# A change to a kernel

A Trainium2 kernel in raw Bass. Each change is traced through the code before it is run; then its result is given, and at the end why.

## The inputs

From the reference program:

~~~python
D_MODEL = 1024
BATCH = 1
SEQ = 512
DEPTH = 2
MIX_WIDTH = D_MODEL
MLA_WIDTH = D_MODEL // 2
SGU_WIDTH = D_MODEL // 4
POOL_WIDTH = D_MODEL // 4
MLA_HEADS = 4
V_HEAD = MLA_WIDTH // MLA_HEADS
QK_NOPE = 64
QK_ROPE = 32
QK_HEAD = QK_NOPE + QK_ROPE
Q_LORA = D_MODEL // 4
KV_LORA = D_MODEL // 8
ROPE_THETA = 10000.0
Q_BLOCK = 128
SGU_HEADS = 4
SGU_HEAD_DIM = SGU_WIDTH // SGU_HEADS
CHUNK = 128
POOL_WINDOWS = (2, 4, 8, 16)
POOL_GROUPS = len(POOL_WINDOWS)
POOL_GROUP_DIM = POOL_WIDTH // POOL_GROUPS
IN_WIDTH = Q_LORA + KV_LORA + QK_ROPE + 2 * SGU_WIDTH + POOL_WIDTH
FFN_HIDDEN = -(-8 * D_MODEL // (3 * 256)) * 256
EPS = 1e-6
HG_HEADS = 4
HG_HEAD_DIM = 128
HG_DIM = HG_HEADS * HG_HEAD_DIM
GLA_HEADS = 4
GLA_DK = 64
GLA_DV = 128
GLA_KDIM = GLA_HEADS * GLA_DK
GLA_VDIM = GLA_HEADS * GLA_DV
GLA_RANK = 16
GLA_TAU = 16.0
LA_CHUNK = 64
NSA_HEADS = 8
NSA_KV_GROUPS = 2
NSA_REP = NSA_HEADS // NSA_KV_GROUPS
NSA_DH = 64
NSA_DIM = NSA_HEADS * NSA_DH
SLC_BLK = 64
def setup_inputs(seed=0):
    out = dict(first_inputs(seed))
    for name, value in second_inputs(seed + 1).items():
        if name != "x":
            out[name + "_2"] = value
    return out
def setup_inputs(seed=0):
    import zlib
    import numpy as np
    out = dict(_drawn_inputs(seed))
    spreads = {}
    factors = {'g_mix_norm': 3.57,
     'g_q_lat': 8.0,
     'g_kv_lat': 4.229,
     'g_q_head': 7.56,
     'g_k_head': 8.0,
     'g_sgu_v': 26.944,
     'b_spatial': 8.0,
     'g_out_mla': 6.026,
     'g_out_sgu': 8.0,
     'g_out_pool': 8.0,
     'g_ffn_norm': 6.457,
     'norm1_g_2': 4.216,
     'hg_lb_2': 8.0,
     'hg_norm_g_2': 44.994,
     'gla_b_2': 4.319,
     'gla_norm_g_2': 43.733,
     'cmp_pos_k_2': 157.688,
     'cmp_pos_v_2': 123.098,
     'cmp_w1_k_2': 10.016,
     'cmp_w2_k_2': 9.751,
     'norm2_g_2': 19.251,
     'final_norm_g_2': 25.788,
     'cmp_w1_v_2': 2.724}
    for name, (base, spread) in spreads.items():
        noise = np.random.default_rng([zlib.crc32(name.encode()), seed]).standard_normal(out[name].shape)
        drawn = base * np.exp(spread * noise) if base else spread * noise
        out[name] = __import__('jax').numpy.asarray(drawn.astype(out[name].dtype))
    for name, factor in factors.items():
        out[name] = (out[name] * factor).astype(out[name].dtype)
    return out
~~~

## The kernel

This version passes the check below. Parts that the changes do not touch are left out, as marked.

~~~python
import math
from contextlib import ExitStack
import numpy as np
import concourse.bass as bass
from concourse import mybir
F32 = mybir.dt.float32
F32R = mybir.dt.float32r
I32 = mybir.dt.int32
U32 = mybir.dt.uint32
ACT = mybir.ActivationFunctionType
ALU = mybir.AluOpType
AX_X = mybir.AxisListType.X
P = 128
T = 512
NT = T // P
D = 1024
ND = D // P
# ... lines 18 to 33 left out
def columns(spec):
    out, at = {}, 0
    for name, n in spec:
        out[name] = slice(at, at + n)
        at += n
    return out, at
CONST, NCONST = columns([
    ("ident", P), ("levels", 7 * P), ("ones", P), ("negdiag", P), ("rot2", P), ("rot1", P), ("ind", 12), ("causalT", P),
    ("cos2", T), ("sin2", T), ("negcmp", NT * NCMP), ("invcount", 32), ("invwin", 2),
    ("invfreq", 1), ("eps", 1), ("eps96", 1), ("validcmp", NT), ("lb", 8)])
COLUMNS = slice(CONST["invcount"].start, NCONST)
# ... lines 45 to 51 stand in the diff
NPAR = max(NPAR1, NPAR2)
class Signal:
    def __init__(self, sem, per, start=0):
        self.sem, self.per, self.start = sem, per, start
    def __call__(self, n, k):
        return self.sem, n * self.per + (self.start + k)
def build(nc, xT, pos, wstream, params, const, outT):
    ctx = ExitStack()
    with ctx:
        def sb(name, shape, dt=F32):
            return ctx.enter_context(nc.sbuf_tensor(name, shape, dt))
        def signal(name, per, start=0):
            return Signal(ctx.enter_context(nc.semaphore(name)), per, start)
# ... lines 65 to 69 left out
        par = sb("par", [P, NPAR])
# ... lines 71 to 90 left out
        bank = [ctx.enter_context(nc.psum_tensor(f"bank{i}", [P, T], F32)) for i in range(8)]
# ... lines 92 to 95 left out
        sg_std, sg_rstd = tok[:, 96:100], tok[:, 100:104]
# ... lines 97 to 101 left out
        def C(name, rows=slice(0, P)):
            return cst[rows, CONST[name]]
        def view(off, *dims):
            n = int(np.prod(dims))
            assert off + n <= MIX, (off, dims)
            a = arena[:, off:off + n]
            if len(dims) == 1:
                return a
            if len(dims) == 2:
                return a.rearrange("p (a b) -> p a b", a=dims[0])
            return a.rearrange("p (a b c) -> p a b c", a=dims[0], b=dims[1])
# ... lines 113 to 119 stand in the diff
            ("v", 13312, (NT, 256)), ("win_b", 14336, (T + 16,)), ("kvlat", 17424, (T,)), ("sqkr", 17936, (T,)),
            ("sqlat", W0, (3, T)), ("hsq", 20384, (5, T)), ("pin", 23968, (2, T + 16)),
            ("win_a", 25024, (T + 16,)), ("ta", 23968, (T,)), ("tb", 24480, (T,))]}
        aprobT = [view(14864 + 1280 * e, 1280) for e in range(2)]
        m1["cos"], m1["sin"] = rope1[:, 0, :], rope1[:, 1, :]
        low_part = arena[:, MIX + GAP:MIX + GAP + ND * T].rearrange("p (a b) -> p a b", a=ND)
        qx, kx, rope_t, amask, mixsq = low_part[:, 0:3], low_part[:, 3:6], low_part[:, 6], low_part[:, 7], low_part
        mix = h
        m2 = {}
        at = 0
# ... lines 130 to 141 left out
        nprob = [[view((W0, W0 + 2560, 2048)[i] + 1280 * e, 1280) for e in range(2)] for i in range(3)]
# ... lines 143 to 174 left out
        def rest_bank(j):
            return bank[(0, 1, 5, 0, 2, 4, 7, 2)[j]]
# ... lines 177 to 241 left out
        wo_r = signal("w_out_input_ready", ND)
# ... lines 243 to 267 left out
        sg_rs = signal("sgu_rstd", 1)
        sg_w = signal("sgu_weights_masked", 4)
        sg_v = signal("sgu_values_normed", NT)
        sg_mm = signal("sgu_mixed", 2)
        sg_z = signal("sgu_biased", 2)
# ... lines 273 to 277 left out
        pl_o = signal("pool_out", 2)
        mx_sq = signal("mix_squares", 4)
# ... lines 280 to 286 stand in the diff
        mx_n = signal("mix_normed", 4)
        wo_mm = signal("w_out_product", ND)
        at_z = signal("attention_mask_laid", 2)
        at_s = signal("attention_pair_scores", 8)
        at_m = signal("attention_pair_masked", 8)
# ... lines 292 to 299 stand in the diff
        ns_m = later(at_m, 32)
        ns_e = later(at_e, 32)
        ns_w = later(at_w, 16)
        ns_c = later(at_c, 8)
        ns_t = later(at_t, 64)
        ns_o = later(at_o, 64)
        ns_v = later(at_v, 8)
# ... lines 307 to 395 left out
        def diag4(s):
            off = W0 + 2048 * s
# ... lines 398 to 448 left out
        def _(sp):
# ... lines 450 to 452 left out
            def params_in(n):
                sp.dma_start(par[:, :], params[bass.ds(n, 1)].rearrange("a p n -> p (a n)")).then_inc(s_par.sem, 16)
# ... lines 455 to 505 left out
        def _(pe):
            def product(out, lhsT, rhs, start=True, stop=True):
                return pe.matmul(out, lhsT, rhs, start=start, stop=stop)
            ALL = slice(0, P)
            def token_sums(b, parts):
                for m in range(NT):
                    for i, (a, rows) in enumerate(parts):
                        last = product(b[:, m:m + 1], a[rows, m * P:m * P + P], C("ones", rows)[:, 0:1],
                                       i == 0, i == len(parts) - 1)
                return last
# ... lines 516 to 519 left out
            def norm_sum(n, parts):
                token_sums(bank[6], [(usq[:, j, :], ALL) for j in parts]).then_inc(n_ss.sem, 1)
# ... lines 522 to 555 left out
            def w_out(nf, l, split, hi, lo, order):
                for j in range(ND):
                    pe.wait_ge(*split(l, j + 1))
                    for n, k in enumerate(order):
                        if j == 0:
                            pe.wait_ge(*wo_r(nf, n + 1))
                        last = halves_product(out_bank(j)[:, :], j % 2, k, hi[k], lo[k], n == 0, n == ND - 1)
                    last.then_inc(wo_mm.sem, 1)
            def ffn(nf, norm_pass, nsq):
                def gate_up(g, r, it):
                    for w, (banks, used) in enumerate(((bank[0:3], gate_s), (bank[3:6], act_ready))):
# ... lines 567 to 577 left out
                        if first:
                            pe.wait_ge(*n_ac(norm_pass, ND - 2))
                            pe.wait_ge(*n_sq(norm_pass, ND))
                            token_sums(bank[7], [(nsq[:, 0, :], ALL), (nsq[:, ND - 1, :], ALL)]).then_inc(n_ss.sem, 1)
# ... lines 582 to 625 left out
            def mixer1(l):
# ... lines 627 to 629 left out
                def dense(g, s, blocks=range(ND)):
                    if 0 in blocks:
                        pe.wait_ge(*w1_split(l, s + 1 if g else 0))
                        z_wait(g)
                    for k in blocks:
                        if g == 0 and k == ND // 2:
                            pe.wait_ge(*w1_split(l, 1))
                        if g == 0:
                            pe.wait_ge(*u_ready(l, k + 1))
                        last = block_product(z_bank(g)[:, :], weights1(s), k, u_hi[k], u_lo[k], k == 0, k == ND - 1)
                    if ND - 1 in blocks:
                        last.then_inc(z_mm.sem, 1)
                def values(part):
                    pe.wait_ge(*w1_split(l, 5 + part))
                    if part == 0:
                        pe.wait_ge(*z_out(l, 3))
                    outs = [bank[1 + m // 2][:, (m % 2) * 256:(m % 2) * 256 + 256] for m in range(NT)]
                    token_tile(weights1(4 + part), range(4 * part, 4 * part + 4), 256, outs).then_inc(z_mm.sem, 1)
                def lat_sum(i):
                    blocks = ((0, 1), (2,))[i]
                    pe.wait_ge(*z_sq(l, blocks[-1] + 1))
                    token_sums(bank[3 + i], [(m1["sqlat"][:, c, :], ALL) for c in blocks]).then_inc(lat_ss.sem, 1)
                def lat_spread(i):
                    pe.wait_ge(*lat_rc(l, i + 1))
                    spread(bank[3 + i], four(lat_rstd, i)).then_inc(lat_rs.sem, 1)
                def head_sum(i):
                    pe.wait_ge(*hd_sq(l, (3, 5)[i]))
                    parts = ((0, 0), (1, 1), (2, 2)) if i == 0 else ((3, 0), (4, 1))
                    for m in range(NT):
                        for n, (c, ind) in enumerate(parts):
                            last = product(bank[6][:, 4 * m:4 * m + 4], m1["hsq"][:, c, m * P:m * P + P],
                                           C("ind")[:, 4 * ind:4 * ind + 4], n == 0, n == len(parts) - 1)
                    last.then_inc(hd_ss.sem, 1)
                def rotate(i):
                    pe.wait_ge(*hd_n(l, 3 * i + 3))
                    product(bank[(5, 3)[i]][:, :], C("rot1"), (qx, kx)[i][:, 2, :]).then_inc(hd_rot.sem, 1)
                dense(0, 0)
                dense(1, 1)
                dense(2, 2)
                pe.wait_ge(s_const, 16)
# ... lines 670 to 683 stand in the diff
                pe.wait_ge(*lat_n(l, 2))
                for i in range(3):
                    z_wait(6 + i)
                    for c in range(2):
                        at = c * 384 + i * P
                        last = product(bank[(6 + i) % 3][:, :], ring[:, 6 % RING, at:at + P], m1["qlat"][:, c, :],
# ... lines 690 to 723 left out
                dense(17, 8)
                def score_pair(w):
                    for t in range(NT):
# ... lines 727 to 733 left out
                            product(outs[e], qx[rows, w, t * P:t * P + P], kx[rows, w, 0:n], True, False)
                        for e in range(2):
# ... lines 736 to 768 stand in the diff
                pe.wait_ge(*hd_r(l, 2))
                pe.wait_ge(*pl_r(l, 2))
                def gated(b):
                    for hh in range(2):
                        hd = 2 * b + hh
                        for m in range(NT):
                            last = product(bank[4 + b][64 * hh:64 * hh + 64, m * P:m * P + P],
                                           m1["v"][:, m, hd * 64:hd * 64 + 64],
                                           par[:, PAR1["w_sp"]][:, hd * P:hd * P + P])
# ... lines 778 to 781 left out
                turn_pair(0, 0)
                pe.wait_ge(*at_m(l, 7))
                pe.wait_ge(*sg_v(l, NT))
                pe.wait_ge(*sg_w(l, 4))
                gated(0)
# ... lines 787 to 793 stand in the diff
                dense(18, 9, (0, 1))
# ... lines 795 to 807 stand in the diff
                pe.wait_ge(*sg_z(l, 2))
                mix_sum(0)
# ... lines 810 to 818 stand in the diff
                        last = block_product(b[:, :], weights1(10 + j), k, mix_hi[k], mix_lo[k],
# ... lines 820 to 832 stand in the diff
                        pe.wait_ge(*mx_c(l, 1))
                    else:
                        pe.wait_ge(*x_ready(2 * l + 1, j - 2))
                    out_part(j, 1, heads_bank(j)).then_inc(wo_a.sem, 1)
                    out_part(j, 0, rest_bank(j)).then_inc(wo_mm.sem, 1)
            def mixer2(l):
# ... lines 839 to 938 left out
                def rotation(i):
# ... lines 940 to 943 left out
                    product(rotation_bank(i)[:, :], C("rot2"), raw_block(i)).then_inc(rp_mm.sem, 1)
# ... lines 945 to 1045 left out
                def pair_turn(w, st):
# ... lines 1047 to 1050 left out
                    for e in range(2):
# ... lines 1052 to 1054 left out
                        for t in range(st, NT):
                            off = PS0[t] + st * P
# ... lines 1057 to 1059 left out
                def pair_pv(w, blocks):
# ... lines 1061 to 1068 left out
                    at = 128 * win + 64 * (j // 2)
# ... lines 1070 to 1176 left out
        def _(po):
# ... lines 1178 to 1206 left out
            def mixer2(l):
# ... lines 1208 to 1217 left out
                def split_merge(i):
# ... lines 1219 to 1222 left out
                    else:
                        po.wait_ge(*wo_mm(l + LAYERS, i - NMERGE - 1))
# ... lines 1225 to 1234 left out
            def ffn(l, nf, base, mix, per):
                def split(s, it=0):
# ... lines 1237 to 1239 left out
                    if s < 2:
                        po.wait_ge(*wo_mm(nf, ND - 1 + s))
# ... lines 1242 to 1276 left out
        def _(sc):
            def eps(rows, name="eps"):
                return C(name, rows)
            def std(out, b, scale, done, eps_name="eps"):
                sc.activation(out, b[:, 0:NT], ACT.Sqrt, bias=eps(ALL, eps_name), scale=scale).then_inc(done.sem, 1)
            ALL = slice(0, P)
            def front(n, nf, first=False):
                if not first:
                    sc.wait_ge(*s_par(nf, 16))
                for j in range(ND):
# ... lines 1287 to 1291 left out
                    if first and j == 4:
                        sc.dma_start(par[:, ND:NPAR], params[0, :, ND:NPAR]).then_inc(s_par.sem, 16)
                        sc.dma_start(cst[:, TABLES], const[:, TABLES]).then_inc(s_const, 16)
                    sc.activation(bank[j][:, :], x[:, j, :], ACT.Copy, scale=g)
                    sc.activation(u_hi[j], x[:, j, :], ACT.Copy, scale=g).then_inc(u_h.sem, 1)
# ... lines 1297 to 1301 left out
            def ffn(n, nf, gains, nsq):
                for j in range(ND):
                    sc.wait_ge(*x_ready(n, j + 1))
                    sc.activation(h_hi[:, j, :], x[:, j, :], ACT.Copy, scale=gains[:, j:j + 1]).then_inc(h_h.sem, 1)
# ... lines 1306 to 1309 left out
                sc.activation(rstd[:, 0, :], bank[6][:, :], ACT.Copy).then_inc(n_rp.sem, 1)
# ... lines 1311 to 1317 left out
            def mixer1(l):
# ... lines 1319 to 1321 left out
                def copy_z(g, dst, square=None, rows=ALL, done=None):
# ... lines 1323 to 1325 left out
                    sc.activation(dst, z_bank(g)[:, :], ACT.Copy).then_inc(z_out.sem, 1)
# ... lines 1327 to 1334 left out
                for b in range(2):
# ... lines 1336 to 1338 left out
                    sc.activation(m1["v"][:, 2 * b:2 * b + 2, :].rearrange("p a b -> p (a b)"), bank[1 + b][:, :],
                                  ACT.Copy).then_inc(z_out.sem, 1)
                sc.wait_ge(*sg_va(l, 1))
                sc.activation(sg_std, sg_std, ACT.Sqrt).then_inc(sg_sd.sem, 1)
                for c in range(3):
                    copy_z(6 + c, qx[:, c, :], m1["hsq"][:, c, :], done=hd_sq)
                for c in range(2):
                    copy_z(9 + c, kx[:, c, :], m1["hsq"][:, 3 + c, :], done=hd_sq)
                for m in range(2):
                    copy_z(11 + m, m1["V"][:, m, :])
                sc.wait_ge(*hd_ss(l, 1))
                sc.activation(hd_std[:, 0:16], bank[6][:, 0:16], ACT.Sqrt, bias=eps(ALL, "eps96")).then_inc(hd_sd.sem, 1)
                copy_z(13, m1["pin"][:, 0, 16:16 + T])
                sc.wait_ge(*hd_v(l, 1))
                sc.activation(hd_std[:, 16:32], hd_std[:, 16:32], ACT.Sqrt, bias=eps(ALL), scale=1 / QK1)\
                    .then_inc(hd_sd.sem, 1)
# ... lines 1355 to 1360 stand in the diff
                    for e in range(2):
                        c = 8 * w + 4 * e + t
                        p_ = nprob[w][e][:, PS0[t]:PS0[t] + (t + 1) * P]
# ... lines 1364 to 1376 stand in the diff
                def out_high(c):
                    sc.activation(mix_hi[c], bank[2 + c % 2][:, :], ACT.Copy, scale=par[:, PAR1["g_out"]][:, c:c + 1])\
                        .then_inc(wo_h.sem, 1)
# ... lines 1380 to 1383 left out
                copy_pair(0, 0)
                exp_pair(1, 2)
# ... lines 1386 to 1397 stand in the diff
                    sc.wait_ge(*pl_mm(l, b + 1))
                    sc.activation(mixsq[:, 6 + b, :], pool_bank(b)[:, :], ACT.Square, scale=col).then_inc(pl_q.sem, 1)
                    sc.activation(mix[:, 6 + b, :], pool_bank(b)[:, :], ACT.Copy, scale=col).then_inc(pl_o.sem, 1)
                for b in range(2):
# ... lines 1402 to 1414 stand in the diff
                sc.wait_ge(*mx_ss(l, 3))
                std(four(mx_std, 2), bank[5], 1 / 512, mx_sd)
                sc.wait_ge(*mx_rs(l, 3))
                sc.activation(rstd[:, 1, :], bank[5][:, :], ACT.Copy).then_inc(mx_c.sem, 1)
            def mixer2(l):
                def copy_out(key):
# ... lines 1421 to 1423 left out
                    if name in ("hi", "gv"):
                        sc.wait_ge(*y_mm(l, 4 if name == "hi" else 8))
                        src = bank[i + (0 if name == "hi" else 4)]
                        sc.activation(m2["hv" if name == "hi" else "gv"][:, i, :], src[:, :], ACT.Copy,
                                      scale=rstd4[:, i:i + 1]).then_inc(y_out.sem, 1)
# ... lines 1429 to 1443 left out
                    elif name == "gdec":
                        col = par[:, PAR2["gla_b"]][:, i:i + 1]
                        sc.activation(m2["gk"][:, i, :], b[:, :], ACT.Abs, bias=col).then_inc(gl_s.sem, 1)
# ... lines 1447 to 1458 left out
                def high(n, half):
# ... lines 1460 to 1465 left out
                    sc.activation(weights2(s)[0][:, c], ring[:, t % RING, c], ACT.Copy).then_inc(w2_a.sem, 1)
                def gate_copy(r):
                    sc.wait_ge(*mg_mm(l, r + 1))
                    sc.activation(m2["sig0"][:, r, :], bank[6 + r % 2][:, :], ACT.Copy).then_inc(mg_c.sem, 1)
                norm_std(2 * l + 4)
                for j in range(ND):
                    sc.wait_ge(*hn(l, j + 1))
                    sc.activation(h_hi[:, j, :], low_part[:, j, :], ACT.Copy).then_inc(hh_t.sem, 1)
# ... lines 1474 to 1479 left out
                for i in range(2):
                    sc.wait_ge(*gl_s(l, i + 1))
                    sc.activation(m2["gk"][:, i, :], m2["gk"][:, i, :], ACT.Exp, scale=-1.0).then_inc(gl_s.sem, 1)
# ... lines 1483 to 1485 left out
                for i in range(2):
                    sc.wait_ge(*gl_s(l, i + 3))
                    sc.activation(m2["gk"][:, i, :], m2["gk"][:, i, :], ACT.Ln, bias=1.0).then_inc(gl_s.sem, 1)
# ... lines 1489 to 1507 left out
                def out_sum(hd):
                    sc.wait_ge(*lo_ss(l, hd + 1))
                    sc.activation(four(lo_var, hd), pv_bank(hd)[:, 0:NT], ACT.Copy).then_inc(lo_o.sem, 1)
# ... lines 1511 to 1545 left out
                sc.activation(lo_std, lo_var, ACT.Sqrt, bias=eps(ALL), scale=1 / P).then_inc(lo_sd.sem, 1)
                def cmp_hidden(kv):
                    b = bank[5 - kv]
                    sc.wait_ge(*ch_mm(l, 2 * kv + 2))
                    sc.activation(small[:, 40 + kv:41 + kv], b[:, 2 * NCMP:2 * NCMP + 1], ACT.Copy).then_inc(ch_b.sem, 1)
                    sc.wait_ge(*ch_b(l, kv + 1))
                    sc.activation(m2["hid"][:, 62 * (1 - kv):62 * (1 - kv) + 62], b[:, 0:62], ACT.Gelu_apprx_tanh,
                                  bias=small[:, 40 + kv:41 + kv]).then_inc(ch_g.sem, 1)
# ... lines 1554 to 1556 left out
                def cmp_copy(hd):
                    sc.wait_ge(*cs_t(l, hd + 1))
                    rows = slice(32 * (hd % 4), 32 * (hd % 4) + NCMP)
                    sc.activation(m2["cmpT"][rows, hd // 4, :], bank[4 + hd % 2][0:NCMP, :], ACT.Copy).then_inc(cs_o.sem, 1)
# ... lines 1561 to 1566 left out
                sc.activation(m2["vc"], bank[5][:, 0:P], ACT.Copy).then_inc(cc_o.sem, 1)
# ... lines 1568 to 1664 left out
        def _(ve):
            def mul(out, a, b):
                return ve.tensor_tensor(out, a, b, ALU.mult)
            def add(out, a, b):
                return ve.tensor_tensor(out, a, b, ALU.add)
# ... lines 1670 to 1681 left out
            def w_out(n, nf, gains, nsq, joined=None):
                def low(j):
                    ve.wait_ge(*h_h(nf, j + 1))
                    ve.scalar_tensor_tensor(h_lo[:, j, :], x[:, j, :], gains[:, j:j + 1], h_hi[:, j, :].bitcast(F32),
                                            ALU.mult, ALU.subtract).then_inc(f_ready.sem, 1)
                    if 0 < j < ND - 1:
                        squares_added(n, nsq, bank[6], j)
                for j in range(ND):
                    if joined is not None:
                        joined(j)
                    else:
                        ve.wait_ge(*wo_mm(nf, j + 1))
                        add(x[:, j, :], x[:, j, :], out_bank(j)[:, :]).then_inc(x_ready.sem, 1)
# ... lines 1695 to 1697 left out
            def ffn(n, nf, last=False):
                ve.wait_ge(*n_sd(n, 1))
                inverse(n_rc)
                def hidden(g, r, it):
# ... lines 1702 to 1716 left out
                    ve.tensor_scalar(hi, sil[:, r, :], 1.0, None, ALU.mult).then_inc(act_h.sem, 1)
# ... lines 1718 to 1723 left out
                for j in range(ND):
                    ve.wait_ge(*down_out(nf, j + 1))
                    add(x[:, j, :], x[:, j, :], bank[j][:, :]).then_inc(x_ready.sem, 1)
# ... lines 1727 to 1734 left out
            def mixer1(l):
                def gain(name, j, rows=slice(0, P)):
                    return par[rows, PAR1[name]][:, j:j + 1]
                def normed(out, src, g, rs, sig):
                    ve.scalar_tensor_tensor(out, src, g, rs, ALU.mult, ALU.mult).then_inc(sig.sem, 1)
                ve.memset(amask[:, 0:3 * P], 0.0).then_inc(at_z.sem, 1)
                ve.tensor_copy(amask[:, 3 * P:4 * P], C("negdiag")).then_inc(at_z.sem, 1)
                ve.wait_ge(*s_par(l, 16))
                for hd in range(4):
                    w = par[:, PAR1["w_sp"]][:, hd * P:hd * P + P]
                    mul(w, w, C("causalT")).then_inc(sg_w.sem, 1)
                ve.wait_ge(*n_sd(2 * l, 1))
                ve.scalar_tensor_tensor(e4, std4, EPS, std4, ALU.mult, ALU.mult).then_inc(n_e.sem, 1)
# ... lines 1748 to 1751 left out
                def variance(out, ss, scale, done):
                    ve.scalar_tensor_tensor(out, ss, scale, e4, ALU.mult, ALU.add).then_inc(done.sem, 1)
# ... lines 1754 to 1790 left out
                add(hd_std[:, 16:32].rearrange(by_head, m=NT), bank[6][:, 0:16].rearrange(by_head, m=NT),
                    kr2.unsqueeze(2).broadcast_to([P, NT, HEADS1])).then_inc(hd_v.sem, 1)
# ... lines 1793 to 1795 left out
                mul(hd_rope.rearrange(by_head, m=NT), hd_rstd[:, 16:32].rearrange(by_head, m=NT),
                    rstd4.unsqueeze(2).broadcast_to([P, NT, HEADS1])).then_inc(hd_rr.sem, 1)
# ... lines 1798 to 1802 left out
                for c in range(3):
                    ve.wait_ge(*hd_rs(l, c + 4))
                    normed(kx[:, c, :], kx[:, c, :], gain(("g_kn", "g_kn", "g_kr")[c], 0), bank[(3, 4, 6)[c]][:, :], hd_n)
                def rope(i):
# ... lines 1807 to 1810 left out
                    mul(rope_t, bank[(5, 3)[i]][:, :], m1["sin"]).then_inc(hd_t.sem, 1)
                    mul(v, v, m1["cos"]).then_inc(hd_t.sem, 1)
                    ve.wait_ge(*hd_t(l, 2 * i + 2))
                    add(v, v, rope_t).then_inc(hd_r.sem, 1)
# ... lines 1815 to 1824 stand in the diff
                        ve.memset(small[:, 60 + t:61 + t], 0.0)
                        for e in range(2):
                            c = 8 * w + 4 * e + t
                            n = (t + 1) * P
                            last = ve.tensor_tensor_reduce(
                                nprob[w][e][:, PS0[t]:PS0[t] + n], bank[4 + 2 * (t % 2) + e][:, 0:n],
                                amask[:, 4 * P - n:4 * P], op0=ALU.add, op1=ALU.min, scale=-1.0, scalar=3e38,
# ... lines 1832 to 1864 left out
                def low_part_of(n):
                    c = n
                    ve.wait_ge(*wo_h(l, n + 1))
                    if c >= 4:
                        ve.tensor_tensor(mix_lo[c], mix[:, c, :], mix_hi[c].bitcast(F32), ALU.subtract)\
                            .then_inc(wo_r.sem, 1)
                    else:
                        ve.scalar_tensor_tensor(mix_lo[c], bank[2 + c % 2][:, :], gain("g_out", c),
                                                mix_hi[c].bitcast(F32), ALU.mult, ALU.subtract).then_inc(wo_r.sem, 1)
                ve.wait_ge(*at_z(l, 2))
                def gate_values(b):
                    ve.wait_ge(*sg_mm(l, b + 1))
# ... lines 1877 to 1884 stand in the diff
                mask_pair(1, (0, 1))
                scale_pair(0)
# ... lines 1887 to 1891 left out
                low_part_of(0)
                pool_means(1)
                ve.wait_ge(*z_mm(l, 19))
# ... lines 1895 to 1916 stand in the diff
                        mul(hb, hb, rstd[:, 1, :]).then_inc(wo_f.sem, 1)
                        ve.wait_ge(*wo_f(l, j + 1))
# ... lines 1919 to 1921 left out
                    add(x[:, j, :], x[:, j, :], heads()).then_inc(wo_b.sem, 1)
                    ve.wait_ge(*wo_mm(l, j + 1))
                    second = rest_bank(j)[:, :]
                    ve.wait_ge(*wo_b(l, j + 1))
                    add(x[:, j, :], x[:, j, :], second).then_inc(x_ready.sem, 1)
                w_out(2 * l + 1, l, par[:, PAR1["g_ffn"]], squares[1], joined)
            def mixer2(l):
# ... lines 1929 to 1932 left out
                for j in range(ND):
                    ve.scalar_tensor_tensor(low_part[:, j, :], x[:, j, :], par[:, PAR2["g_in"]][:, j:j + 1],
                                            bank[7][:, :], ALU.mult, ALU.mult).then_inc(hn.sem, 1)
# ... lines 1936 to 1945 left out
                for i in range(4):
# ... lines 1947 to 1949 left out
                    ve.tensor_scalar(kk, kk, om, None, ALU.mult).then_inc(hf_k.sem, 1)
                    ve.tensor_scalar(f, f, om, lb, ALU.mult, ALU.add).then_inc(hf_f.sem, 1)
                    ve.wait_ge(*hf_f(l, 2 * i + 1))
                    ve.tensor_scalar(f, f, 1e-19, None, ALU.max).then_inc(hf_f.sem, 1)
                for i in range(2):
# ... lines 1955 to 1959 left out
                    ve.tensor_scalar(f, f, 1 / 16, None, ALU.mult).then_inc(gl_f.sem, 1)
                def place(v, group0, heads):
                    for n, (hd, _, _) in enumerate(heads):
# ... lines 1963 to 1970 left out
                        at = CONST["ident"].start + v * P
# ... lines 1972 to 1990 left out
                def lin_out(hd):
# ... lines 1992 to 1995 left out
                    ve.scalar_tensor_tensor(y, pv_bank(hd)[:, :], g, y, ALU.mult, ALU.mult).then_inc(lo_y.sem, 1)
# ... lines 1997 to 2005 left out
                for u, q, k, lf, heads in LIN:
                    X = m2["X"]
                    ve.memset(X, 0.0).then_inc(ln_x0.sem, 1)
                    for v in range(1, 10):
# ... lines 2010 to 2019 left out
                        if v <= 8:
                            add(halves(X, m, 0), halves(X, m, 0), ends(lf, m, 1)).then_inc(ln_x.sem, 1)
# ... lines 2022 to 2025 left out
                        if v <= 8:
                            ve.wait_ge(*ln_x(l, c8 + 1))
                            add(halves(lf, m, 1), halves(lf, m, 1), ends(lf, m, 0)).then_inc(ln_p.sem, 1)
# ... lines 2029 to 2053 left out
                ve.tensor_copy(cv[:, 2, 0:32:2], par[:, PAR2["pos_v"]]).then_inc(cv_o.sem, 1)
                ve.tensor_copy(ck[:, 2, 0:32:2], par[:, PAR2["pos_k"]]).then_inc(cv_o.sem, 1)
                ve.memset(m2["hid"][:, 124:126], 0.0).then_inc(cv_o.sem, 1)
                def rope(i):
# ... lines 2058 to 2060 left out
                    mul(ropes, rotation_bank(i)[:, :], C("sin2")).then_inc(rp_p.sem, 1)
                    mul(ropec, raw_block(i), C("cos2")).then_inc(rp_p.sem, 1)
                    ve.wait_ge(*rp_p(l, 2 * i + 2))
                    if 1 <= i < 5:
                        add(m2["nq"][:, i - 1, :], ropec, ropes).then_inc(rp_o.sem, 1)
                        return
                    dst = m2[{0: "ck", 5: "ks", 6: "kw"}[i]]
                    for g in range(2):
                        src = slice(64 * g, 64 * g + 64)
                        add(dst[0:64, g, :], ropec[src, :], ropes[src, :]).then_inc(rp_o.sem, 1)
                        d = 1 if i == 0 else 0
                        add(dst[64:P, g, 0:T - d], ropec[src, d:T], ropes[src, d:T]).then_inc(rp_o.sem, 1)
# ... lines 2073 to 2245 left out
            for j in range(ND):
                ve.scalar_tensor_tensor(h[:, j, :], x[:, j, :], par[:, PAR1["g_in"]][:, j:j + 1], bank[7][:, :],
                                        ALU.mult, ALU.mult).then_inc(o_ready.sem, 1)
# ... lines 2249 to 2257 left out
def constants(hg_lb):
# ... lines 2259 to 2272 left out
    for m in range(P):
        at = m % 32
# ... lines 2275 to 2336 left out
def stream2(w_in, w1_k, w1_v, branches, w_out, gate, up, down):
    sizes = dict(hq=512, hf=512, hi=512, hog=512, gq=256, gk=256, gv=512, glr=16, gog=512, nq=512, nkc=128,
                 nvc=128, nks=128, nvs=128, nkw=128, nvw=128, ngate=24, mgate=3072)
    s, at = {}, 0
# ... lines 2341 to 2356 left out
def by_block(g):
    return g.reshape(-1, P).T
# ... lines 2359 to 2370 left out
def kernel(**inputs):
# ... lines 2372 to 2375 left out
    for l in range(LAYERS):
# ... lines 2377 to 2379 left out
        params.append(params_of(PAR1, {
            "g_in": by_block(a["g_mix_norm"][l]), "g_q": by_block(a["g_q_lat"][l]),
            "g_kv": by_block(a["g_kv_lat"][l]), "g_qn": np.tile(a["g_q_head"][l][:64], 2)[:, None],
# ... lines 2383 to 2389 stand in the diff
    for l in range(LAYERS):
        p = {k[:-2]: v[l] for k, v in a.items() if k.endswith("_2") and k != "final_norm_g_2"}
        tiles.append(stream2(p["w_in"], p["cmp_w1_k"], p["cmp_w1_v"],
                             (p["w_br_hg"], p["w_br_gla"], p["w_br_nsa"]), p["w_out"], p["w_ffn_gate"],
                             p["w_ffn_up"], p["w_ffn_down"]))
        params.append(params_of(PAR2, {
            "g_in": by_block(p["norm1_g"]), "g_hg": by_block(p["hg_norm_g"]), "gla_b": by_block(p["gla_b"]),
            "g_gla": by_block(p["gla_norm_g"]), "g_ffn": by_block(p["norm2_g"]), "w_gla": p["gla_w2"],
            "pos_k": p["cmp_pos_k"].reshape(16, P).T, "pos_v": p["cmp_pos_v"].reshape(16, P).T,
            "w2_k": np.concatenate([p["cmp_w2_k"]] * 2, 1), "w2_v": p["cmp_w2_v"]}))
    params.append(params_of(PAR1, {"g_in": by_block(a["final_norm_g_2"])}))
# ... lines 2401 to 2415 left out
~~~

## The check

Each version is built for the chip and then run in the instruction-level simulator with its race detector on. The run must end, and the outputs must be finite and agree with the reference within bounds. A version can fail by a data race, a semaphore race, a deadlock, NaN or inf, wrong values, a read of memory that it has not written, or a refusal by the build. The simulator fills memory that was never written with NaN and refuses most reads of bytes that still belong to an earlier tile. The race detector takes semaphore waits and drains, with what follows from them, as order. Queue order serves between TensorE's matmuls and transposes, except in the row-tile case below; on another engine it does not order a compute instruction's write after an earlier compute instruction's read, whatever the distance. It also counts as data races, when nothing orders them, two engines on one PSUM bank and 32-partition quadrant, reads included; two matmuls from different row tiles of one tiling mode into one bank and quadrant; and two Pool instructions in which different Q7 cores both read or both write the same 16 partitions, the cores being counted from each operand's start partition. A wait on an engine's compute instruction covers its earlier compute instructions. Most reads of SBUF or PSUM bytes last written under another tensor's name are refused, padding included.

## Change 1, to the kernel above

~~~diff
--- before.py
+++ after.py
@@ -45,7 +45,7 @@
 TABLES = slice(0, CONST["invcount"].start)
 PAR1, NPAR1 = columns([
     ("g_in", ND), ("g_q", 2), ("g_kv", 1), ("g_qn", 1), ("g_qr", 1), ("g_kn", 1), ("g_kr", 1), ("pool_scale", 2), ("g_out", ND),
-    ("g_ffn", ND), ("g_sgu", 256), ("w_sp", 4 * P), ("b_sp", 2 * P), ("w_pool", 256)])
+    ("g_ffn", ND), ("g_sgu", 2), ("w_sp", 4 * P), ("b_sp", 2 * P), ("w_pool", 256)])
 PAR2, NPAR2 = columns([
     ("g_in", ND), ("g_hg", 4), ("gla_b", 2), ("g_gla", 4), ("g_ffn", ND), ("w_gla", 256),
     ("pos_k", 16), ("pos_v", 16), ("w2_k", P), ("w2_v", 64)])
@@ -113,7 +113,9 @@
         W0 = 18848
         ST = [view(W0 + 2048 * i, 4, T) for i in range(2)]
         PS0 = [0, P, 3 * P, 6 * P]
-        PT0 = [0, 4 * P, 7 * P, 9 * P]
+        PT0 = [0, 4 * P, 8 * P, 7 * P]
+        TURNS = ((0,), (1, 3), (2,))
+        TURN0 = [(PT0[g[0]], sum(NT - st for st in g) * P) for g in TURNS]
         sq = view(W0 + 5120, 2, T)
         m1 = {name: view(at, *dims) for name, at, dims in [
             ("V", 4096, (NT, T)), ("win_m", 6144, (2, T)), ("u", 7168, (2, T)), ("qlat", 10240, (2, T)),
@@ -280,7 +282,7 @@
         sg_sq = signal("sgu_gated_squares", 2)
         pl_q = signal("pool_out_squares", 2)
         mx_ss = signal("mix_sum", 3)
-        mx_v = signal("mix_variance", 1)
+        mx_v = signal("mix_squares_added_and_variance", 6)
         mx_sd = signal("mix_std", 3)
         mx_rc = signal("mix_rstd", 3)
         mx_rs = signal("mix_rstd_spread", 3)
@@ -292,8 +294,8 @@
         at_e = signal("attention_pair_exped", 8)
         at_w = signal("attention_pair_weights", 2)
         at_c = signal("attention_pair_scaled", 2)
-        at_t = signal("attention_block_turned", 16)
-        at_o = signal("attention_block_copied", 16)
+        at_t = signal("attention_block_turned", 12)
+        at_o = signal("attention_block_copied", 12)
         at_v = signal("attention_pair_pv", 2)
         ns_z = later(at_z, 2)
         ns_s = later(at_s, 32)
@@ -670,14 +672,14 @@
                 pe.wait_ge(*n_ac(2 * l, ND - 2))
                 pe.wait_ge(*n_sq(2 * l, ND))
                 norm_sum(2 * l, (0, ND - 1))
-                lat_sum(0)
                 dense(3, 3)
                 norm_spread(2 * l)
+                lat_sum(0)
+                values(0)
+                lat_spread(0)
                 lat_sum(1)
                 pe.wait_ge(*z_sq(l, 4))
                 token_sums(bank[5], [(m1["sqkr"], slice(0, 32))]).then_inc(kr_ss.sem, 1)
-                values(0)
-                lat_spread(0)
                 values(1)
                 lat_spread(1)
                 pe.wait_ge(*tile_in(l, 0, PER1, 6))
@@ -736,33 +738,35 @@
                             rows = slice(32 * (2 * w + e), 32 * (2 * w + e) + 32)
                             last = product(outs[e], qx[rows, 2, t * P:t * P + P], kx[rows, 2, 0:n], False, True)
                         last.then_inc(at_s.sem, 1)
-                def turn_pair(w, st):
-                    if st == 0:
+                def turn_pair(w, g):
+                    if g == 0:
                         pe.wait_ge(*at_c(l, w + 1))
                     for e in range(2):
-                        c = 8 * w + 2 * st + e
+                        c = 6 * w + 2 * g + e
                         if c >= 2:
                             pe.wait_ge(*at_o(l, c - 1))
-                        for t in range(st, NT):
-                            off = PS0[t] + st * P
-                            last = pe.transpose(bank[e][:, (t - st) * P:(t - st + 1) * P],
-                                                nprob[w][e][:, off:off + P], C("ident"))
+                        for st in TURNS[g]:
+                            at = PT0[st] - TURN0[g][0]
+                            for t in range(st, NT):
+                                off = PS0[t] + st * P
+                                last = pe.transpose(bank[e][:, at + (t - st) * P:at + (t - st + 1) * P],
+                                                    nprob[w][e][:, off:off + P], C("ident"))
                         last.then_inc(at_t.sem, 1)
                 def pv_pair(w):
                     if w:
                         pe.wait_ge(*wo_r(l, 2))
                         pe.wait_ge(*mx_sq(l, 2))
-                    for st in range(NT):
-                        pe.wait_ge(*at_o(l, 8 * w + 2 * st + 2))
+                    for st in (0, 1, 3, 2):
+                        pe.wait_ge(*at_o(l, 6 * w + 2 * (0, 1, 2, 1)[st] + 2))
                         for e in range(2):
                             c = (2 * w + e) * P
                             last = product(bank[2 + e][:, st * P:T], m1["V"][:, st, c:c + P],
-                                           aprobT[e][:, PT0[st]:PT0[st] + (NT - st) * P], st == 0, st == NT - 1)
+                                           aprobT[e][:, PT0[st]:PT0[st] + (NT - st) * P], st == 0, st == 2)
                     last.then_inc(at_v.sem, 1)
-                MIXED = ((4, 5), (6, 7), (0, 1, 2, 3))
+                MIXED = (4, 6, 0)
                 def mix_sum(i):
-                    pe.wait_ge(*((sg_sq, pl_q, mx_sq)[i](l, (2, 2, 4)[i])))
-                    token_sums(bank[(4, 6, 5)[i]], [(mixsq[:, c, :], ALL) for c in MIXED[i]]).then_inc(mx_ss.sem, 1)
+                    pe.wait_ge(*mx_v(l, (3, 3, 6)[i]))
+                    token_sums(bank[(4, 6, 5)[i]], [(mixsq[:, MIXED[i], :], ALL)]).then_inc(mx_ss.sem, 1)
                 def mix_spread(i):
                     pe.wait_ge(*mx_rc(l, i + 1))
                     spread(bank[(4, 6, 5)[i]], four(mx_rstd, i)).then_inc(mx_rs.sem, 1)
@@ -787,7 +791,6 @@
                 turn_pair(0, 1)
                 gated(1)
                 turn_pair(0, 2)
-                turn_pair(0, 3)
                 pv_pair(0)
                 turn_pair(1, 0)
                 pe.wait_ge(*at_m(l, 8))
@@ -795,13 +798,12 @@
                 dense(18, 9, (2, 3))
                 turn_pair(1, 1)
                 dense(18, 9, (4, 5))
+                dense(18, 9, (6, 7))
                 turn_pair(1, 2)
-                dense(18, 9, (6, 7))
-                turn_pair(1, 3)
                 for b in range(2):
                     pe.wait_ge(*pl_m(l, b + 1))
                     if b:
-                        pe.wait_ge(*at_o(l, 16))
+                        pe.wait_ge(*at_o(l, 12))
                     product(pool_bank(b)[:, :], par[:, PAR1["w_pool"]][:, b * P:b * P + P],
                             m1["win_m"][:, b, :]).then_inc(pl_mm.sem, 1)
                 pv_pair(1)
@@ -810,9 +812,6 @@
                 pe.wait_ge(*pl_o(l, 2))
                 pe.wait_ge(*z_out(l, 19))
                 mix_sum(1)
-                mix_spread(0)
-                mix_spread(1)
-                mix_sum(2)
                 def out_part(j, part, b):
                     blocks = ((4, 5, 6, 7), (0, 1, 2, 3))[part]
                     for k in blocks:
@@ -820,13 +819,18 @@
                                              k == blocks[0], k == blocks[-1])
                     return last
                 pe.wait_ge(*wo_r(l, 4))
+                pe.wait_ge(*mx_sq(l, 4))
                 for j in range(2):
                     pe.wait_ge(*w1_split(l, 10 + j + 1))
                     out_part(j, 1, heads_bank(j)).then_inc(wo_a.sem, 1)
+                    if j == 0:
+                        mix_spread(0)
+                        mix_spread(1)
+                        mix_sum(2)
+                pe.wait_ge(*wo_r(l, ND))
+                out_part(0, 0, rest_bank(0)).then_inc(wo_mm.sem, 1)
                 mix_spread(2)
-                pe.wait_ge(*wo_r(l, ND))
-                for j in range(2):
-                    out_part(j, 0, rest_bank(j)).then_inc(wo_mm.sem, 1)
+                out_part(1, 0, rest_bank(1)).then_inc(wo_mm.sem, 1)
                 for j in range(2, ND):
                     pe.wait_ge(*w1_split(l, 10 + j + 1))
                     if j == 2:
@@ -1355,6 +1359,10 @@
                 for m in range(2, NT):
                     copy_z(12 + m, m1["V"][:, m, :])
                 copy_z(16, m1["pin"][:, 1, 16:16 + T])
+                sc.wait_ge(*sg_rs(l, 1))
+                for m in range(NT):
+                    sc.activation(m1["v"][:, m, :], m1["v"][:, m, :], ACT.Copy, scale=sg_rstd[:, m:m + 1])\
+                        .then_inc(sg_v.sem, 1)
                 copy_z(17, m1["u"][:, 0, :])
                 def exp_pair(w, t):
                     sc.wait_ge(*at_m(l, NT * w + t + 1))
@@ -1364,13 +1372,13 @@
                         last = sc.activation(p_, p_, ACT.Exp, bias=small[:, c:c + 1], scale=-1.0,
                                              accum_out=small[:, 16 + c:17 + c])
                     last.then_inc(at_e.sem, 1)
-                def copy_pair(w, st):
-                    if w and st == 0:
+                def copy_pair(w, g):
+                    at, n = TURN0[g]
+                    if w and g == 0:
                         sc.wait_ge(*at_v(l, 1))
                     for e in range(2):
-                        sc.wait_ge(*at_t(l, 8 * w + 2 * st + e + 1))
-                        sc.activation(aprobT[e][:, PT0[st]:PT0[st] + (NT - st) * P],
-                                      bank[e][:, 0:(NT - st) * P], ACT.Copy).then_inc(at_o.sem, 1)
+                        sc.wait_ge(*at_t(l, 6 * w + 2 * g + e + 1))
+                        sc.activation(aprobT[e][:, at:at + n], bank[e][:, 0:n], ACT.Copy).then_inc(at_o.sem, 1)
                 def out_square(c):
                     sc.wait_ge(*at_v(l, c // 2 + 1))
                     sc.activation(mixsq[:, c, :], bank[2 + c % 2][:, :], ACT.Square).then_inc(mx_sq.sem, 1)
@@ -1386,12 +1394,11 @@
                 copy_pair(0, 1)
                 exp_pair(1, 3)
                 copy_pair(0, 2)
-                copy_pair(0, 3)
                 for c in range(2):
                     out_square(c)
                     out_high(c)
-                for st in range(NT):
-                    copy_pair(1, st)
+                for g in range(3):
+                    copy_pair(1, g)
                 copy_z(18, m1["u"][:, 1, :])
                 for b in range(2):
                     col = par[:, PAR1["pool_scale"]][:, b:b + 1]
@@ -1402,13 +1409,15 @@
                     sc.wait_ge(*sg_g(l, b + 1))
                     sc.activation(mixsq[:, 4 + b, :], mix[:, 4 + b, :], ACT.Square).then_inc(sg_sq.sem, 1)
                 for c in (2, 3):
-                    out_square(c)
-                sc.wait_ge(*mx_v(l, 1))
+                    sc.wait_ge(*at_v(l, 2))
+                    out_high(c)
+                sc.wait_ge(*mx_v(l, 4))
                 sc.activation(four(mx_std, 0), four(mx_std, 0), ACT.Sqrt).then_inc(mx_sd.sem, 1)
                 sc.wait_ge(*mx_ss(l, 2))
                 std(four(mx_std, 1), bank[6], 1 / 256, mx_sd)
                 for c in (2, 3):
-                    out_high(c)
+                    sc.wait_ge(*wo_r(l, c + 1))
+                    out_square(c)
                 for c in range(4, ND):
                     sc.wait_ge(*mx_n(l, c - 3))
                     sc.activation(mix_hi[c], mix[:, c, :], ACT.Copy).then_inc(wo_h.sem, 1)
@@ -1815,10 +1824,6 @@
                 rope(0)
                 pool_input(1)
                 rope(1)
-                ve.wait_ge(*sg_rs(l, 1))
-                for m in range(NT):
-                    ve.scalar_tensor_tensor(m1["v"][:, m, :], m1["v"][:, m, :], sg_rstd[:, m:m + 1],
-                                            par[:, PAR1["g_sgu"]], ALU.mult, ALU.mult).then_inc(sg_v.sem, 1)
                 def mask_pair(w, tiles):
                     for t in tiles:
                         ve.wait_ge(*at_s(l, NT * w + t + 1))
@@ -1877,8 +1882,9 @@
                     ve.wait_ge(*z_out(l, 18 + b))
                     v = mix[:, 4 + b, :]
                     bias = par[:, PAR1["b_sp"]][:, b * P:b * P + P].unsqueeze(1).broadcast_to([P, NT, P])
-                    add(v.rearrange("p (a b) -> p a b", a=NT), bank[4 + b][:, :].rearrange("p (a b) -> p a b", a=NT),
-                        bias).then_inc(sg_z.sem, 1)
+                    ve.scalar_tensor_tensor(v.rearrange("p (a b) -> p a b", a=NT),
+                                            bank[4 + b][:, :].rearrange("p (a b) -> p a b", a=NT), gain("g_sgu", b),
+                                            bias, ALU.mult, ALU.add).then_inc(sg_z.sem, 1)
                     ve.wait_ge(*sg_z(l, b + 1))
                     mul(v, v, m1["u"][:, b, :]).then_inc(sg_g.sem, 1)
                 mask_pair(0, range(NT))
@@ -1895,22 +1901,33 @@
                 low_part_of(1)
                 assert steps[0] == pw.per, steps[0]
                 gate_values(1)
+                def squares_joined(c, d):
+                    add(mixsq[:, c, :], mixsq[:, c, :], mixsq[:, d, :]).then_inc(mx_v.sem, 1)
+                squares_joined(0, 1)
+                ve.wait_ge(*pl_q(l, 2))
+                squares_joined(6, 7)
+                ve.wait_ge(*sg_sq(l, 2))
+                squares_joined(4, 5)
+                low_part_of(2)
                 ve.wait_ge(*mx_ss(l, 1))
                 variance(four(mx_std, 0), bank[4][:, 0:NT], 1 / 256, mx_v)
+                low_part_of(3)
                 for i in range(2):
                     ve.wait_ge(*mx_sd(l, i + 1))
                     inverse(mx_rc, four(mx_rstd, i), four(mx_std, i))
+                for c in (2, 3):
+                    ve.wait_ge(*mx_sq(l, c + 1))
+                    ve.wait_ge(*mx_v(l, c + (-1 if c == 2 else 2)))
+                    squares_joined(0, c)
                 ve.wait_ge(*pl_o(l, 2))
                 for i in range(2):
                     ve.wait_ge(*mx_rs(l, i + 1))
                     for c in ((4, 5), (6, 7))[i]:
                         normed(mix[:, c, :], mix[:, c, :], gain("g_out", c), bank[(4, 6)[i]][:, :], mx_n)
-                low_part_of(2)
-                low_part_of(3)
+                for n in range(4, ND):
+                    low_part_of(n)
                 ve.wait_ge(*mx_sd(l, 3))
                 inverse(mx_rc, four(mx_rstd, 2), four(mx_std, 2))
-                for n in range(4, ND):
-                    low_part_of(n)
                 def joined(j):
                     def heads():
                         hb = heads_bank(j)[:, :]
@@ -2383,7 +2400,7 @@
             "g_qr": np.tile(a["g_q_head"][l][64:], 4)[:, None], "g_kn": np.tile(a["g_k_head"][l][:64], 2)[:, None],
             "g_kr": np.tile(a["g_k_head"][l][64:], 4)[:, None], "pool_scale": by_block(a["pool_scale"][l]),
             "g_out": np.concatenate([by_block(a[n][l]) for n in ("g_out_mla", "g_out_sgu", "g_out_pool")], 1),
-            "g_ffn": by_block(a["g_ffn_norm"][l]), "g_sgu": np.broadcast_to(a["g_sgu_v"][l], (P, 256)),
+            "g_ffn": by_block(a["g_ffn_norm"][l]), "g_sgu": by_block(a["g_sgu_v"][l]),
             "w_sp": a["w_spatial"][l].transpose(2, 0, 1).reshape(P, 4 * P),
             "b_sp": np.broadcast_to(b, (2, 2, 64, P)).transpose(1, 2, 0, 3).reshape(P, 2 * P),
             "w_pool": diagonal_blocks(a["w_pool"][l])}))
~~~

### Trace

1. The diff, hunk by hunk.
- PAR1: `g_sgu` shrinks from 256 to 2 columns.
- `PT0` becomes [0, 512, 1024, 896]; new `TURNS`, `TURN0`.
- `mx_v` per 1 to 6; `at_t`, `at_o` per 16 to 12.
- PE front: `lat_sum(0)`, `values(0)`, `lat_spread(0)` reordered (banks 1 to 5).
- `turn_pair` grouped into 3 turns (banks 0, 1); `pv_pair` order 0, 1, 3, 2 (banks 2, 3); `mix_sum` waits on `mx_v` and sums one block.
- PE drops `turn_pair(*, 3)`; the pool product waits `at_o(l, 12)`.
- PE tail: `mx_sq(l, 4)` wait added; `mix_spread`, `mix_sum(2)` moved among the `out_part` calls.
- ACT: scales `m1["v"]` by `sg_rstd`, increments `sg_v`; `copy_pair` grouped; `out_high(2,3)` and `out_square(2,3)` swapped.
- DVE: `v` scaling removed; `gate_values` applies `g_sgu`; `squares_joined` adds `mixsq` blocks; `low_part_of` moved.
- Host: `g_sgu` by `by_block`.

2. Turn layout. `TURN0`: g=0 gives (0, 512); g=1 gives (PT0[1]=512, (3+1)·128=512); g=2 gives (1024, 256). In g=1, st=1 has `at`=0 and fills columns 0:384; st=3 has `at`=896−512=384 and fills 384:512. `copy_pair` lands them at `aprobT` 512:896 and 896:1024, matching PT0[1] and PT0[3]; g=2 ends at 1280, the view's size. Every transpose stays within the 512 columns of its bank, and every copied column is written.

3. `at_t` and `at_o` counts. Each gets 2 pairs × 3 groups × 2 = 12 per layer. For c = 6w+2g+e, the earlier use of `bank[e]` is c−2, whose copy is increment c−1: `at_o(l, c - 1)` fits (c=2 waits 1, c=6 waits 5, c=11 waits 10). `pv_pair` indexes `(0, 1, 2, 1)[st]`: st=0 waits 2, st=1 waits 4, st=3 waits 4, st=2 waits 6, plus 6w. These match the groups. `later(at_t, 64)` is defined in lines left out. The accumulation starts at st=0 over all 512 columns, and the Trainium skill, PSUM — Partial Sum Buffer, has later matmuls without `first_mm` add where bits are set, so order 0, 1, 3, 2 gives the same sum.

4. `g_sgu` arithmetic. In `gated(b)`, output partition 64·hh+i is channel (2b+hh)·64+i = 128b+p. `by_block` gives column b, partition p = g[128b+p]. The gain is per channel and commutes with the token mixing, so (bank·g)+bias equals the old value. One tensor input is in PSUM, all start at partition 0: legal.

5. ACT scaling of `v`. It waits `sg_rs(l, 1)` and increments `sg_v` four times, as PE's `sg_v(l, NT)` needs. ACT wrote `v` itself; the printed `sg_va` wait precedes the `sg_std` root, but the DVE lines tying `sg_va` and `sg_rs` to reads of `v` are left out. No finding rests on them.

6. `mx_v` increments on DVE, in order: (0,1)=1, (6,7)=2, (4,5)=3, `variance`=4, (0,2)=5, (0,3)=6. Six matches per. `mix_sum(0)` and `(1)` wait 3, ACT's root waits 4, `mix_sum(2)` waits 6. The loop waits `mx_v` 1 for c=2 and 5 for c=3, ordering the writes to block 0.

7. Is `squares_joined(0, 1)` ordered after its writers? It has no wait of its own. ACT order is `out_square(0)`, `out_high(0)`, `out_square(1)`, `out_high(1)`; `low_part_of(1)` waits `wo_h(l, 2)`, which covers both squares. Blocks 6,7 wait `pl_q(l, 2)`, blocks 4,5 wait `sg_sq(l, 2)`. All three reads are covered.

8. Banks 2, 3 between ACT and DVE. `low_part_of(2)` reads bank 2 after `wo_h` 3, while ACT's `out_high(3)` reads bank 3. `out_square(2)` waits `wo_r(l, 3)` and `out_square(3)` waits `wo_r(l, 4)`, so the readers never share a bank. PE waits `wo_r(l, 4)` and `mx_sq(l, 4)` before the first `out_part`.

9. A cycle in the tail? DVE: joins, `low_part_of(2)`, `mx_ss` 1, variance, `low_part_of(3)`, `mx_sd` 1 and 2, inverses, `mx_sq` 3 and 4. ACT: `out_high`, `mx_v` 4, `mx_ss` 2, squares needing `wo_r` 3, 4. PE issues `mix_sum(0)` and `(1)` after `mx_v` 3 only. Then `mix_spread(0,1)` need `mx_rc` 1, 2, given before the joins; `mix_sum(2)` needs `mx_v` 6, which DVE gives before waiting `mx_rs`. `wo_r(l, ND)` needs `mx_n` and ACT's copies, which precede its `mx_ss` 3 wait. `mix_spread(2)` needs `mx_rc` 3, now after `low_part_of(4..7)`, with `mx_ss` 3 already given. The chain runs through.

10. Aliasing of `mixsq`. `mixsq` is `low_part`; `mix_lo` is defined in lines left out, so whether `low_part_of(2)` overlaps `mixsq[:, 2]` cannot be read here. Blocks 0:3, 3:6 are `qx`, `kx`, and 7 is `amask`; ACT already wrote those blocks as squares, and the joins follow those squares by waits.

11. Bank 5 and `mix_sum(2)`. Its last DVE reader is `gate_values(1)`, covered by `pe.wait_ge(*sg_z(l, 2))`. `rest_bank(0)` is bank 0, written before `mix_spread(2)`; `rest_bank(1)` is bank 1. Banks 0, 1 are freed through the `at_o` and `pl_o` waits, unless `heads_bank` or `pool_bank`, both left out, name them. `mix_spread(0)` into bank 4 follows `variance` through `mx_rc` 1; `mix_spread(1)` follows ACT's `std` through `mx_sd` 2 and `mx_rc` 2.

12. PE front order. New: `dense(3,3)`, `norm_spread`, `lat_sum(0)` into bank 3, `values(0)` into banks 1, 2, `lat_spread(0)`, `lat_sum(1)`, then the `z_sq(l, 4)` wait and the sum into bank 5. `values(0)` formerly stood behind `z_sq(l, 4)`; it now has `z_out(l, 3)` and, from `lat_sum(0)`, `z_sq(l, 2)`. With `bank[(6 + i) % 3]` as the pattern, g=1 sits in bank 1, g=2 in bank 2, g=3 in bank 0. Does ACT's square of g=2 read bank 2 after the copy that gives `z_out` 3? `copy_z` prints `activation(dst, z_bank(g), Copy).then_inc(z_out)` after three hidden lines and before further hidden lines. If the square follows the copy and reads the bank, increment `z_sq` 3 is not awaited before `values(0)` writes bank 2. If it reads `dst` or precedes the copy, `z_out(l, 3)` covers it. `dense` reuses banks through `z_wait` too, whose body is hidden, and for g=0 through the printed `u_ready` waits. The deciding lines are left out.

13. Deadlock in the front? `lat_spread(0)` needs `lat_rc` 1, from `lat_ss` 1, issued earlier; `lat_sum(1)` now comes later, and the printed `lat_rc(l, i + 1)` is counted per i. The DVE and ACT order between the two is left out.

14. Weighing. The printed counts, banks and values all agree, and no printed cycle exists. The riskiest printed new accesses are `out_square(2,3)` on banks 2, 3, closed by `sc.wait_ge(*wo_r(l, c + 1))`, and `squares_joined(0, 1)`, closed by `wo_h(l, 2)`. The open point is `values(0)` losing the `z_sq(l, 4)` wait, guarded by `pe.wait_ge(*z_out(l, 3))`; a race there is possible but not shown by printed lines. The forecast is a pass, with a data race as the main alternative.

Verdict before the run: it passes the check (chance of passing: 62 in 100).

### Result

The version passed the check. It also gave the right result on a Trainium2 chip.

## Why change 1 passed

A near version failed with a data race:

~~~text
PsumBankConflict: PSUM bank conflict (core 0): DVE READ(bank2) and the earlier Activation READ(bank2) both use PSUM bank 2, partitions 0-31, and nothing orders them: the earlier instruction is Activation instruction #112 and engine DVE is only synchronized with Activation instructions through #110.
Prior Instruction I-9456 : ACT Activation wait:S[attention_pair_pv]>=R[Activation_tmp_9259] out=[dt.float32@arena_set+27136:[[34304, 128], [1, 512]]] in=[dt.float32@bank2_set:[[512, 128], [1, 512]], 0, 1, 0] func=ActivationFunctionType.Square  update:S[mix_squares]++1
[cut]
~~~

From that version to this one:

~~~diff
--- before.py
+++ after.py
@@ -1412,10 +1412,11 @@
                     sc.wait_ge(*at_v(l, 2))
                     out_high(c)
-                for c in (2, 3):
-                    out_square(c)
                 sc.wait_ge(*mx_v(l, 4))
                 sc.activation(four(mx_std, 0), four(mx_std, 0), ACT.Sqrt).then_inc(mx_sd.sem, 1)
                 sc.wait_ge(*mx_ss(l, 2))
                 std(four(mx_std, 1), bank[6], 1 / 256, mx_sd)
+                for c in (2, 3):
+                    sc.wait_ge(*wo_r(l, c + 1))
+                    out_square(c)
                 for c in range(4, ND):
                     sc.wait_ge(*mx_n(l, c - 3))
@@ -1908,15 +1909,15 @@
                 ve.wait_ge(*sg_sq(l, 2))
                 squares_joined(4, 5)
+                low_part_of(2)
                 ve.wait_ge(*mx_ss(l, 1))
                 variance(four(mx_std, 0), bank[4][:, 0:NT], 1 / 256, mx_v)
-                low_part_of(2)
                 low_part_of(3)
+                for i in range(2):
+                    ve.wait_ge(*mx_sd(l, i + 1))
+                    inverse(mx_rc, four(mx_rstd, i), four(mx_std, i))
                 for c in (2, 3):
                     ve.wait_ge(*mx_sq(l, c + 1))
                     ve.wait_ge(*mx_v(l, c + (-1 if c == 2 else 2)))
                     squares_joined(0, c)
-                for i in range(2):
-                    ve.wait_ge(*mx_sd(l, i + 1))
-                    inverse(mx_rc, four(mx_rstd, i), four(mx_std, i))
                 ve.wait_ge(*pl_o(l, 2))
                 for i in range(2):
~~~

The easiest place to break was banks 2 and 3, which hold the second `pv_pair` result. Each has three readers for c = 2, 3: ScalarE's `out_high(c)` and `out_square(c)`, and VectorE's `low_part_of(c)`, all on `bank[2 + c % 2]`.

The deciding rule comes from the Trainium skill, PSUM — Partial Sum Buffer: two engines on one bank and quadrant collide, read against read included. The message applies the same rule.

In the near version `out_square(2)` followed the two `out_high` calls at once. `low_part_of(2)` waits only `wo_h(l, 3)`, given by `out_high(2)`. ScalarE's order was `out_high(2)`, `out_high(3)`, `out_square(2)`. This fits the message: VectorE is synchronized through #110, and the unordered Square on bank2 that increments `mix_squares` is #112. The VectorE reader is `low_part_of(2)`: it is the only read of bank 2 between the `wo_h(l, 3)` wait and the `wo_h(l, 4)` wait of `low_part_of(3)`.

In this version the squares move down behind `sc.wait_ge(*wo_r(l, c + 1))`. `out_square(2)` waits for 3 and `out_square(3)` for 4, the increments of `low_part_of(2)` and `low_part_of(3)`. Each bank is read in the order `out_high`, `low_part_of`, `out_square`, with a semaphore at each step.

The new wait makes no cycle. The squares now follow the first two `mx_sd` roots, and the `mx_sq` waits of `squares_joined(0, c)` come after both `low_part_of` calls. The kernel before the change ran the squares ahead of `out_high`, so `wo_h` covered them.

The trace in hindsight. Step 8 decided it: it named banks 2 and 3 as shared by two engines and closed the risk with `wo_r` 3 and 4, the wait the near version lacked. Step 9 says too much with "after `mx_v` 3 only": PE also waits `sg_z(l, 2)` before `mix_sum(0)`, and `pl_o(l, 2)` and `z_out(l, 19)` before `mix_sum(1)`; all three are given earlier, so its conclusion holds.

Steps 3, 5, 10, 11, 12 and 13 rested in part on left-out lines (`later`, `sg_rs`, `mix_lo`, `heads_bank`, `pool_bank`, `copy_z`, `z_wait`). The pass with the race detector on settles those doubts for the check: `values(0)` without the `z_sq(l, 4)` wait is ordered against ScalarE's reads of banks 1 and 2, `low_part_of(2)` does not race with `mixsq`, and the front order has no cycle. The chip run gave the right result as well.

To carry over. When a change reorders ScalarE and VectorE readers of one PSUM bank, list every reader of that bank and check that the semaphore awaited by one engine covers the other engine's last read before it. Reads against reads need that order too.
